# A change to a kernel

A Trainium2 kernel in raw Bass. Each change is traced through the code before it is run; then its result is given, and at the end why.

## The inputs

From the reference program:

~~~python
D_MODEL = 2048
BATCH = 1
SEQ = 256
DEPTH = 1
CHUNK = 64
Q_BLOCK = 128
MIX_WIDTH = D_MODEL
MLA_HEADS = 8
MLA_Q_RANK = 512
MLA_KV_RANK = 256
MLA_NOPE_DIM = 128
MLA_ROPE_DIM = 64
MLA_V_DIM = 128
FOX_HEADS = 8
FOX_HEAD_DIM = 128
D_FF = 5632
MACARON_WEIGHT = 0.5
ROPE_THETA = 10000.0
EPS = 1e-6
N_MOD = 9
FOX_WIDTH = FOX_HEADS * FOX_HEAD_DIM
IN_SIZES = (MLA_Q_RANK, MLA_KV_RANK, MLA_ROPE_DIM, FOX_WIDTH, FOX_WIDTH, FOX_WIDTH, FOX_HEADS)
IN_WIDTH = sum(IN_SIZES)
IN_OFFSETS = tuple(int(v) for v in np.cumsum(IN_SIZES)[:-1])
kernel_name = "hybrid_mla_fox_macaron_adaln_block"
_drawn_inputs = setup_inputs
def setup_inputs(seed: int = 0) -> dict:
    key = jax.random.key(seed)
    ks = jax.random.split(key, 32)
    f32 = jnp.float32
    L, D = DEPTH, D_MODEL
    def w(k, shape, fan_in, mult=1.0):
        return jax.random.normal(k, shape, f32) * (mult * fan_in ** -0.5)
    def gain(k, dim):
        return 1.0 + 0.05 * jax.random.normal(k, (L, dim), f32)
    return {
        "x": jax.random.normal(ks[0], (BATCH, SEQ, D), f32),
        "c": jax.random.normal(ks[1], (BATCH, D), f32),
        "w_ada": w(ks[2], (L, D, N_MOD * D), D, 0.5),
        "b_ada": 0.02 * jax.random.normal(ks[3], (L, N_MOD * D), f32),
        "g_ffn1_pre": gain(ks[4], D),
        "g_ffn1_post": gain(ks[5], D),
        "w1_gate": w(ks[6], (L, D, D_FF), D),
        "w1_up": w(ks[7], (L, D, D_FF), D),
        "w1_down": w(ks[8], (L, D_FF, D), D_FF),
        "g_mix_pre": gain(ks[9], D),
        "g_mix_post": gain(ks[10], D),
        "w_in": w(ks[11], (L, D, IN_WIDTH), D),
        "b_forget": jax.random.uniform(ks[12], (L, FOX_HEADS), f32, 1.0, 4.0),
        "g_q_a": gain(ks[13], MLA_Q_RANK),
        "w_uq": w(ks[14], (L, MLA_Q_RANK, MLA_HEADS * (MLA_NOPE_DIM + MLA_ROPE_DIM)), MLA_Q_RANK),
        "g_kv_a": gain(ks[15], MLA_KV_RANK),
        "w_ukv": w(ks[16], (L, MLA_KV_RANK, MLA_HEADS * (MLA_NOPE_DIM + MLA_V_DIM)), MLA_KV_RANK),
        "w_o": w(ks[17], (L, MIX_WIDTH, D), MIX_WIDTH),
        "g_ffn2_pre": gain(ks[18], D),
        "g_ffn2_post": gain(ks[19], D),
        "w2_gate": w(ks[20], (L, D, D_FF), D),
        "w2_up": w(ks[21], (L, D, D_FF), D),
        "w2_down": w(ks[22], (L, D_FF, D), D_FF),
    }
def setup_inputs(seed=0):
    import zlib
    import numpy as np
    out = dict(_drawn_inputs(seed))
    spreads = {}
    factors = {'g_ffn1_pre': 5.306,
     'g_ffn1_post': 6.992,
     'g_mix_pre': 3.447,
     'g_mix_post': 3.882,
     'g_q_a': 8.0,
     'g_kv_a': 6.447,
     'g_ffn2_pre': 5.647,
     'g_ffn2_post': 8.0}
    for name, (base, spread) in spreads.items():
        noise = np.random.default_rng([zlib.crc32(name.encode()), seed]).standard_normal(out[name].shape)
        drawn = base * np.exp(spread * noise) if base else spread * noise
        out[name] = __import__('jax').numpy.asarray(drawn.astype(out[name].dtype))
    for name, factor in factors.items():
        out[name] = (out[name] * factor).astype(out[name].dtype)
    return out
~~~

## The kernel

This version passes the check below. Parts that the changes do not touch are left out, as marked.

~~~python
from contextlib import ExitStack
import numpy as np
import concourse.bass as bass
from concourse import mybir
F32 = mybir.dt.float32
F32R = mybir.dt.float32r
BF16 = mybir.dt.bfloat16
ALU = mybir.AluOpType
ACT = mybir.ActivationFunctionType
AX_X = mybir.AxisListType.X
P = 128
SEQ = 256
TT = SEQ // P
D = 2048
KD = D // P
FF = 5632
Q_RANK, KV_RANK = 512, 256
NOPE, ROPE, DV = 128, 64, 128
HEADS = 8
CHUNK = 64
EPS = 1e-6
N_MOD = 9
IN_WIDTH = Q_RANK + KV_RANK + ROPE + 3 * HEADS * P + HEADS
NB = 512
FB = FF // NB
DB = D // NB
QK = NOPE + ROPE
MLA_SCALE = float(QK) ** -0.5
FOX_SCALE = float(P) ** -0.5
MASKED = -1e38
C_ID, C_TRI, C_ONE, C_MF, C_MM = 0, P, 2 * P, 3 * P, 4 * P
C_COS, C_SIN = 5 * P, 5 * P + TT * ROPE // 2
C_ALL = 5 * P + TT * ROPE
G_PRE = {"ffn1": 144, "mix": 176, "ffn2": 208}
G_POST = {"ffn1": 160, "mix": 192, "ffn2": 224}
G_QA, G_KV = 240, 244
V_ROWS = 246
RING = 4
def pattern(n_w, ada_after):
    seq = []
    for u in range(n_w):
        seq.append(("W", u))
        for _ in range(ada_after.count(u)):
            seq.append(("A", sum(k == "A" for k, _ in seq)))
    return seq
class Block:
    def __init__(self, at, seq, products, quarter):
        self.r, self.w, self.g, self.m = at["r"], at["w"], at["g"], at["m"]
        self.seq = seq
        self.nw = sum(k == "W" for k, _ in seq)
        self.na = len(seq) - self.nw
        self.q = at["q"] if self.na else None
        assert self.na == 8 * quarter
        at["r"] += len(seq)
        at["w"] += self.nw
        at["g"] += products
        at["m"] += bool(self.na)
        at["q"] += quarter
        self.w_end = at["w"]
    def r_of(self, u):
        return self.r + self.seq.index(("W", u))
def make_plan():
    at = dict(r=0, w=0, g=0, m=0, q=0)
    pl = {}
# ... lines 65 to 93 stand in the diff
            fills("fqk", 8, "v")
            fills("qn", 4, "a")
# ... lines 96 to 99 left out
    taken = [(o, owner[:n + 1].count(o)) for n, o in enumerate(owner)]
# ... lines 101 to 103 left out
def build(nc, A, const, out):
    pl, tp, taken = make_plan()
    ctx = ExitStack()
    with ctx:
        def sb(name, shape, dt=F32):
            return ctx.enter_context(nc.sbuf_tensor(name, shape, dt))
        def sem(name):
            return ctx.enter_context(nc.semaphore(name))
# ... lines 112 to 117 left out
        acc = sb("acc", [P, 2, NB])
        tmp = sb("tmp", [P, 2, NB])
        cst = sb("cst", [P, C_ALL])
        msk = sb("msk", [P, 3, P], BF16)
        col = sb("col", [P, V_ROWS])
        mod = sb("mod", [P, N_MOD * KD])
        a_col = sb("a_col", [P, KD])
        g_col = sb("g_col", [P, KD])
        c_col = sb("c_col", [P, 2, KD])
        ssq = sb("ssq", [P, TT, DB])
# ... lines 128 to 133 stand in the diff
        nmax = sb("nmax", [P, 2, TT])
        nbias = sb("nbias", [P, 2, TT])
        rsum = sb("rsum", [P, 2, TT])
# ... lines 137 to 140 left out
        h_hi = sb("h_hi", [P, KD, SEQ], F32R)
        with nc.sbuf_tensor("gate_ffn", [P, D], F32) as gate_ffn:
            pass
        h_lo = sb("h_lo", [P, KD, SEQ], F32R)
        with ExitStack() as mix:
            def mx(name, shape, dt=F32):
                return mix.enter_context(nc.sbuf_tensor(name, shape, dt))
# ... lines 148 to 153 left out
            kv = mx("kv", [P, TT, HEADS * (NOPE + DV)])
            qnT = mx("qnT", [P, HEADS, SEQ])
            knT = mx("knT", [P, HEADS, SEQ])
            qrT = mx("qrT", [P, HEADS, SEQ])
# ... lines 158 to 168 stand in the diff
        raw_landed = [sem(f"raw_landed{i}") for i in range(RING)]
        small_landed = sem("small_landed")
        x_landed = sem("x_landed")
        sel_landed = sem("sel_landed")
        out_stored = sem("out_stored")
# ... lines 174 to 177 left out
        t_full = sem("t_full")
        t_taken = {"v": sem("t_taken_v"), "a": sem("t_taken_a")}
        t_hi = sem("t_hi")
        h_ready = sem("h_ready")
        sum_ready = sem("sum_ready")
        mod_ready = sem("mod_ready")
        dg_ready = sem("dg_ready")
# ... lines 185 to 192 stand in the diff
        rot_ready = sem("rot_ready")
        fz_v = sem("fz_v")
        fz_a = sem("fz_a")
        cum_full = sem("cum_full")
        cum_ready = sem("cum_ready")
        score_full = sem("score_full")
        nbias_ready = sem("nbias_ready")
        exp_ready = sem("exp_ready")
        prob_ready = sem("prob_ready")
        o_full = sem("o_full")
        ohi_ready = sem("ohi_ready")
# ... lines 204 to 209 left out
        def plus(n, i, per):
            return n + i * per if per else n
# ... lines 212 to 227 stand in the diff
        @block.sync
        def _(sp):
# ... lines 230 to 256 left out
            for f, gu, down in (("1", "gu1", "down1"), ("2", "gu2", "down2")):
# ... lines 258 to 286 left out
                    stream(pl["ukv"][b], unit_of(A["w_ukv"], NB, b * NB))
                b0, b1 = pl["wo"][0], pl["wo"][1]
# ... lines 289 to 298 stand in the diff
                r, w = b.r_of(u), b.w + u
                act.wait_ge(raw_landed[r % RING], landed(r, i, per))
                if per or w >= RING:
# ... lines 302 to 329 stand in the diff
                    act.wait_ge(t_full, plus(t_prev, i, per_t))
                for t in range(TT):
                    ins = nc.scalar.activation(s[:, t, :], pair[b.g % 2][:, t, :], ACT.Silu)
                ins.then_inc(evac[b.g % 2], 1)
# ... lines 334 to 356 left out
            act.dma_start(y[G_QA - P:V_ROWS - P, 0, P:2 * P], const["gains_a"]).then_inc(small_landed, 16)
            act.dma_start(fz[:, 0, 0, :], A["b_forget"].rearrange("(o h) -> o h", o=1).to_broadcast([P, HEADS])).then_inc(small_landed, 16)
            act.wait_ge(small_landed, SMALL)
# ... lines 360 to 365 stand in the diff
                hi_unit(first, 0)
                hi_unit(first, 1)
# ... lines 368 to 374 stand in the diff
                    hi_unit(first, u)
                with act.Fori(0, FB - 1) as i:
# ... lines 377 to 389 left out
                for n, b in enumerate(pl[down]):
                    for u in range(22):
                        if n == 0 and u < 2:
                            continue
# ... lines 394 to 399 stand in the diff
                    break
                win = pl["win"]
                hi_unit(win[0], 0)
# ... lines 403 to 409 stand in the diff
                    act.wait_ge(w_used, b.w_end)
                    for t in range(TT):
                        ins = nc.scalar.activation(dst(t), pair[b.g % 2][:, t, :], ACT.Copy)
# ... lines 413 to 465 left out
                for k in range(4):
                    act.wait_ge(t_full, tp["qn"] + k + 1)
# ... lines 468 to 493 stand in the diff
                        nc.scalar.activation(probT[:, m % 2, :], tps[:, (tp["pt"] + m) % 2, 0:3 * P],
                                             ACT.Copy).then_inc(t_taken["a"], 1)
                gate_row(gate_mix, tp["gatemix"], 0, 4)
                for n, b in enumerate(wo):
                    for u in range(8):
                        if n == 0 and u < 4:
                            continue
# ... lines 501 to 506 stand in the diff
        def _(dve):
            def lo_unit(b, u, i=0, per=0, per_w=0, n=NB):
                r, w = b.r_of(u), b.w + u
# ... lines 510 to 516 stand in the diff
                dve.wait_ge(raw_landed[r % RING], landed(r, i, per))
                for k in range(2):
                    j = 2 * (a % 8) + k
                    if j == 0:
                        ins = nc.vector.tensor_scalar(acc[:, q, :], raw[:, r % RING, 0, :], c_col[:, 1, 0:1],
                                                      None, ALU.mult)
                        continue
                    if k:
                        dve.drain()
                    ins = nc.vector.scalar_tensor_tensor(acc[:, q, :], raw[:, r % RING, k, :], c_col[:, 1, j:j + 1],
                                                         acc[:, q, :], ALU.mult, ALU.add)
                ins.then_inc(raw_used, 1)
            def run(b, tasks=None, i=0, per=0, per_w=0, start=0, stop=None, n=NB):
                a = b.seq.index(("W", start)) if start else 0
                z = b.seq.index(("W", stop)) if stop else len(b.seq)
                for at in range(a, z):
                    kind, u = b.seq[at]
                    if kind == "A":
                        ada_unit(b, at, u, i, per)
                        continue
                    if tasks and u in tasks:
                        tasks[u]()
                    lo_unit(b, u, i, per, per_w, n)
            def mod_columns(b, i=0, per_q=0):
                k, c0 = DB * b.na // 8, plus(DB * b.q, i, DB * per_q)
# ... lines 542 to 551 stand in the diff
                    nc.vector.tensor_scalar(ms[:], ssq[:, :, 0], 1.0 / width, EPS, ALU.mult, ALU.add)
                dve.drain()
                nc.vector.reciprocal(inv_ms[:], ms[:]).then_inc(ms_ready, 1)
            def refine(k):
                dve.wait_ge(rstd_ready, k + 1)
                nc.vector.scalar_tensor_tensor(newton[:], rstd[:], -0.5, rstd[:], ALU.mult, ALU.mult)
# ... lines 558 to 605 stand in the diff
                dve.drain()
# ... lines 607 to 625 left out
            def lo_hid(t0, th0, c0, i=0, per_t=0):
                for k in range(2):
                    dve.wait_ge(t_hi, plus(th0 + k + 1, i, per_t))
                    nc.vector.tensor_tensor(hid_lo[:, bass.ds(c0 + 2 * k, 2), :],
                                            tps[:, (t0 + k) % 2, :].rearrange("p (c t) -> p c t", c=2),
# ... lines 631 to 640 stand in the diff
            nc.vector.tensor_copy(msk[:, 0, :], ident)
            nc.vector.tensor_copy(msk[:, 1:3, :], cst[:, C_MF:C_MF + 2 * P].rearrange("p (m q) -> p m q", m=2))
            dve.wait_ge(cols_full, 1)
            nc.vector.tensor_copy(col[:], mps[:, 1, 0:V_ROWS]).then_inc(setup, 1)
# ... lines 645 to 657 stand in the diff
                pre_v = 0 if f == "1" else 6
                lo_unit(first, 0)
                if f == "2":
# ... lines 661 to 673 stand in the diff
                        hidden(first, i, 16, 1)
# ... lines 675 to 694 left out
                for n, b in enumerate(pl[down]):
                    def last_down(n=n):
                        if n:
                            evac_y(pl[down][n - 1], k_y, n - 1, gate_ffn, fills[n - 1])
# ... lines 699 to 706 stand in the diff
                win = pl["win"]
                lo_unit(win[0], 0)
# ... lines 709 to 722 stand in the diff
                                                      None, ALU.mult)
                    ins.then_inc(evac[b.g % 2], 1)
# ... lines 725 to 731 stand in the diff
                    refine(N_KV)
                    for t in range(TT):
                        ins = nc.vector.tensor_scalar(y[:, t, Q_RANK:Q_RANK + KV_RANK], bank[:, t, 0:KV_RANK],
# ... lines 735 to 758 left out
                for n in range(1, 8):
# ... lines 760 to 764 left out
                    if n == 2:
# ... lines 766 to 774 stand in the diff
                        nc.vector.memset(krT[ROPE:P, :], 0.0)
# ... lines 776 to 801 left out
                for t in range(TT):
# ... lines 803 to 805 left out
                    rotate(q1, q2, q1, q2, c, d, [P, HEADS, half]).then_inc(rot_ready, 1)
                run(wo[0], stop=4)
                for k in range(4):
# ... lines 809 to 815 stand in the diff
                        if n >= 2:
                            dve.wait_ge(exp_ready, n - 1)
                        for t in range(TT):
                            k0, k1 = (0, P) if t == 0 else (P, 3 * P)
                            nc.vector.tensor_reduce(nmax[:, n % 2, t:t + 1], bank[:, k0:k1], AX_X, ALU.max)
                        dve.drain()
# ... lines 822 to 843 stand in the diff
                                                ALU.subtract).then_inc(o_ready, 1)
                diagonals(2, tp["gatemix"])
                diagonals(3, tp["gatemix"] + 1)
                for n, b in enumerate(wo):
                    tasks = {}
                    if n:
# ... lines 850 to 857 stand in the diff
                r, w = b.r_of(u), b.w + u
                pe.wait_ge(raw_used, plus(r + 1, i, per))
                for kk in range(2):
                    for t in range(TT):
# ... lines 862 to 867 left out
                        ins = nc.tensor.matmul(o, lo, wh, start=False, stop=last and kk == 1)
                ins.then_inc(w_used, 1)
# ... lines 870 to 881 stand in the diff
                ins.then_inc(t_full, 1)
# ... lines 883 to 895 stand in the diff
                    pe.wait_ge(mod_ready, plus(b.m, i, per_m))
                for k in range(DB * b.na // 8):
                    ins = nc.tensor.matmul(mps[:, 0, k:k + 1], acc[:, k // 4, (k % 4) * P:(k % 4 + 1) * P],
                                           ones[:, 0:1], start=True, stop=True)
                ins.then_inc(sum_ready, 1)
# ... lines 901 to 917 left out
            nc.tensor.transpose(mps[:, 1, 0:P], y[:, 0, 0:P], ident)
# ... lines 919 to 927 stand in the diff
                turn_x(tp["mod" + f], XN["ffn" + f])
# ... lines 929 to 938 stand in the diff
                last = pl[gu][-1]
# ... lines 940 to 1033 left out
                def outputs(m):
                    pe.wait_ge(t_taken["a"], taken[tp["pt"] + m][1])
                    if m >= 2:
                        pe.wait_ge(o_ready, m - 1)
                    h = m % HEADS
                    if m < HEADS:
                        v = [fv[:, t, h * P:(h + 1) * P] for t in range(TT)]
                    else:
                        v = [kv[:, t, h * 2 * P + NOPE:(h + 1) * 2 * P] for t in range(TT)]
                    pt = probT[:, m % 2, :]
                    o = mps[:, m % 2, :]
# ... lines 1045 to 1062 stand in the diff
                with pe.Fori(0, 2) as i:
                    for b in (b0, b1):
# ... lines 1065 to 1072 left out
    cst = np.zeros((P, C_ALL), np.float32)
# ... lines 1074 to 1078 left out
    half = ROPE // 2
    inv = np.float32(10000.0) ** (-np.arange(half, dtype=np.float32) / np.float32(half))
    ang = np.arange(SEQ, dtype=np.float32)[:, None] * inv[None, :].astype(np.float32)
    for at, f in ((C_COS, np.cos), (C_SIN, np.sin)):
# ... lines 1083 to 1102 left out
    cst, sel = constants()
# ... lines 1104 to 1113 left out
~~~

## The check

Each version is built for the chip and then run in the instruction-level simulator with its race detector on. The run must end, and the outputs must be finite and agree with the reference within bounds. A version can fail by a data race, a semaphore race, a deadlock, NaN or inf, wrong values, a read of memory that it has not written, or a refusal by the build. The simulator fills memory that was never written with NaN and refuses most reads of bytes that still belong to an earlier tile. The race detector takes semaphore waits and drains, with what follows from them, as order. Queue order serves between TensorE's matmuls and transposes, except in the row-tile case below; on another engine it does not order a compute instruction's write after an earlier compute instruction's read, whatever the distance. It also counts as data races, when nothing orders them, two engines on one PSUM bank and 32-partition quadrant, reads included; two matmuls from different row tiles of one tiling mode into one bank and quadrant; and two Pool instructions in which different Q7 cores both read or both write the same 16 partitions, the cores being counted from each operand's start partition. A wait on an engine's compute instruction covers its earlier compute instructions. Most reads of SBUF or PSUM bytes last written under another tensor's name are refused, padding included.

## Change 1, to the kernel above

~~~diff
--- before.py
+++ after.py
@@ -65,29 +65,30 @@
     pl["pre"] = [Block(at, pattern_ada(16), 0, 2) for _ in range(4)]
     gu_ada = pattern(16, [4, 5, 7, 8, 10, 11, 13, 14])
     gu = pattern(16, [])
-    pl["gu1"] = [Block(at, gu_ada, 2, 1) for _ in range(FB)]
+    gu_ada0 = pattern(16, list(range(8, 16)))
+    pl["gu1"] = [Block(at, gu_ada if b else gu_ada0, 2, 1) for b in range(FB)]
     pl["down1"] = [Block(at, pattern(22, list(range(5, 21))), 1, 2) for _ in range(DB)]
     win_ada = pattern(8, [3, 4, 4, 5, 5, 6, 6, 7])
-    pl["win"] = [Block(at, win_ada if b in (0, 1, 6, 7) else pattern(8, []), 1, int(b in (0, 1, 6, 7)))
+    pl["win"] = [Block(at, win_ada if b in (1, 5, 6, 7) else pattern(8, []), 1, int(b in (1, 5, 6, 7)))
                  for b in range(8)]
     pl["uq"] = [Block(at, pattern(2, []), 1, 0) for _ in range(3)]
     pl["ukv"] = [Block(at, pattern(1, []), 1, 0) for _ in range(4)]
     pl["wo"] = [Block(at, win_ada, 1, 1) for _ in range(DB)]
-    pl["gu2"] = [Block(at, gu_ada if b == 0 else gu, 2, int(b == 0)) for b in range(FB)]
+    pl["gu2"] = [Block(at, gu_ada0 if b == 0 else gu, 2, int(b == 0)) for b in range(FB)]
     pl["down2"] = [Block(at, pattern(22, []), 1, 0) for _ in range(DB)]
     assert at["q"] == N_MOD * DB
     tp, owner = {}, []
     def fills(name, n, by):
         tp[name] = len(owner)
-        owner.extend(by * n)
+        owner.extend((by * n)[:n])
     for f in ("1", "2"):
-        fills("mod" + f, 8, "v")
+        fills("mod" + f, 8, "va")
         fills("hid" + f, 2 * (FB - 1), "v")
         fills("gate" + f, 2, "a")
         fills("hidlast" + f, 2, "v")
         fills("gateb" + f, 2, "a")
         if f == "1":
-            fills("modmix", 8, "v")
+            fills("modmix", 8, "va")
             fills("qa", 2, "v")
             fills("kv", 1, "v")
             fills("kpe", 1, "v")
@@ -128,6 +129,7 @@
         ms = sb("ms", [P, TT])
         inv_ms = sb("inv_ms", [P, TT])
         newton = sb("newton", [P, TT])
+        warm = sb("warm", [P, 1])
         rstd = sb("rstd", [P, TT])
         kpe = sb("kpe", [P, 2, TT, ROPE])
         fz = sb("fz", [P, 5, TT, HEADS])
@@ -158,11 +160,11 @@
             krT = mx("krT", [P, SEQ])
             sel = mx("sel", [P, HEADS, P])
             cumT = mx("cumT", [P, SEQ])
-            prob = mx("prob", [P, 2, 3 * P])
-            probT = mx("probT", [P, 2, 3 * P])
         hid_hi = sb("hid_hi", [P, FF // P, SEQ], F32R)
         hid_lo = sb("hid_lo", [P, FF // P, SEQ], F32R)
         gate_mix = kv[:, 0, :]
+        prob = y[:, 0, 0:4 * 3 * P].rearrange("p (n k) -> p n k", n=4)
+        probT = y[:, 1, 0:2 * 3 * P].rearrange("p (n k) -> p n k", n=2)
         pair = [ctx.enter_context(nc.psum_tensor(f"pair{i}", [P, TT, NB], F32)) for i in range(2)]
         tps = ctx.enter_context(nc.psum_tensor("tps", [P, 2, NB], F32))
         mps = ctx.enter_context(nc.psum_tensor("mps", [P, 2, NB], F32))
@@ -185,8 +187,10 @@
         sq_ready = sem("sq_ready")
         ms_ready = sem("ms_ready")
         rstd_ready = sem("rstd_ready")
+        ref_ready = sem("ref_ready")
         x_ready = sem("x_ready")
         xn_ready = sem("xn_ready")
+        xn_ready_a = sem("xn_ready_a")
         cols_full = sem("cols_full")
         setup = sem("setup")
         c_ready = sem("c_ready")
@@ -212,16 +216,17 @@
         N_X0, N_Y1, N_X1, N_QA, N_KV, N_YM, N_XM, N_Y2 = range(8)
         SQ = {}
         n_sq = 0
-        for k, n in ((N_X0, 8), (N_Y1, 8), (N_X1, 8), (N_QA, 2), (N_KV, 2), (N_YM, 8), (N_XM, 8), (N_Y2, 8)):
+        for k, n in ((N_X0, 4), (N_Y1, 8), (N_X1, 4), (N_QA, 2), (N_KV, 2), (N_YM, 8), (N_XM, 4), (N_Y2, 8)):
             SQ[k] = n_sq
             n_sq += n
-        XN = {"ffn1": 0, "mix": 4, "ffn2": 8}
+        XN = {"ffn1": 0, "mix": 2, "ffn2": 4}
         HR = {"ffn1": 0, "mix": 8, "qa": 16, "kv": 18, "ffn2": 19}
         TH = {}
         n_th = 0
         for k, n in (("mod1", 8), ("hid1", 2 * FB), ("modmix", 8), ("qa", 2), ("kv", 1), ("mod2", 8), ("hid2", 2 * FB)):
             TH[k] = n_th
             n_th += n
+        XB = D // 2
         DG = {"ffn1": 0, "mix": 4, "ffn2": 8}
         N_ATT = 2 * HEADS
         block = ctx.enter_context(nc.Block())
@@ -289,10 +294,11 @@
                 with sp.Fori(0, 2) as i:
                     stream(b0, unit_of(A["w_o"], NB, i * (2 * NB)), i, 2 * len(b0.seq), 2)
                     stream(b1, unit_of(A["w_o"], NB, i * (2 * NB) + NB), i, 2 * len(b0.seq), 2)
-            for t in range(TT):
-                sp.wait_ge(x_ready, 8 * 2 + 4 * (t + 1))
-                sp.dma_start(out[t * P:(t + 1) * P, :], x[:, t, :]).then_inc(out_stored, 16)
-            sp.wait_ge(out_stored, 16 * TT)
+            for n in range(4):
+                t, c = n // 2, slice(n % 2 * XB, (n % 2 + 1) * XB)
+                sp.wait_ge(x_ready, 4 * 2 + n + 1)
+                sp.dma_start(out[t * P:(t + 1) * P, c], x[:, t, c]).then_inc(out_stored, 16)
+            sp.wait_ge(out_stored, 16 * 4)
         @block.scalar
         def _(act):
             def hi_unit(b, u, i=0, per=0, per_w=0, n=NB):
@@ -302,28 +308,53 @@
                     act.wait_ge(w_used, plus(w - RING + 1, i, per_w))
                 nc.scalar.activation(w_hi[:, w % RING, :, 0:n], raw[:, r % RING, :, 0:n], ACT.Copy).then_inc(hi_ready, 1)
             def square_x(k):
-                for t in range(TT):
-                    for b in range(DB):
-                        n = 4 * t + b
-                        if k == N_X0:
-                            if n % 4 == 0:
-                                act.wait_ge(x_landed, 16 * TT)
-                        else:
-                            act.wait_ge(x_ready, 8 * {N_X1: 0, N_XM: 1}[k] + n + 1)
+                for n in range(4):
+                    t, c = n // 2, slice(n % 2 * XB, (n % 2 + 1) * XB)
+                    if k == N_X0:
+                        act.wait_ge(x_landed, 16 * TT)
+                    else:
+                        act.wait_ge(x_ready, 4 * {N_X1: 0, N_XM: 1}[k] + n + 1)
+                    place = tmp if n % 2 and k != N_X0 else s
+                    if n >= 2 or k == N_X0:
                         act.drain()
-                        nc.scalar.activation(s[:, t, :], x[:, t, b * NB:(b + 1) * NB], ACT.Square,
-                                             accum_out=ssq[:, t, b:b + 1]).then_inc(sq_ready, 1)
+                    nc.scalar.activation(place[:, :, :].rearrange("p a b -> p (a b)"), x[:, t, c], ACT.Square,
+                                         accum_out=ssq[:, t, n % 2:n % 2 + 1]).then_inc(sq_ready, 1)
+            def warm_root():
+                nc.scalar.activation(warm[:], cst[:, C_ONE:C_ONE + 1], ACT.Sqrt)
+            def normalise_tile1(k):
+                act.wait_ge(ref_ready, k + 1)
+                for h in range(2):
+                    c = slice(h * XB, (h + 1) * XB)
+                    nc.scalar.activation(y[:, 1, c], x[:, 1, c], ACT.Copy, scale=rstd[:, 1:2]).then_inc(xn_ready_a, 1)
             def root(k):
                 act.wait_ge(ms_ready, k + 1)
                 nc.scalar.activation(rstd[:], inv_ms[:], ACT.Sqrt).then_inc(rstd_ready, 1)
-            def hi_mod(t0, dst, n_pieces, between=None):
+            def hi_piece(cp, dst):
+                nc.scalar.activation(dst[:, 2 * cp:2 * cp + 2, :],
+                                     tmp[:, cp % 2, :].rearrange("p (c t) -> p c t", c=2),
+                                     ACT.Copy).then_inc(t_hi, 1)
+            def hi_mod(t0, dst, n_pieces):
                 for cp in range(n_pieces):
-                    if between is not None and cp in (2, 4, 6):
+                    act.wait_ge(t_taken["v"], taken[t0 + cp][1])
+                    hi_piece(cp, dst)
+            def modulate(name, h0, v, between):
+                t0 = tp[name]
+                for cp in range(8):
+                    if cp in (2, 4, 6):
                         between(cp // 2 + 1)
-                    act.wait_ge(t_taken["v"], taken[t0 + cp][1])
-                    nc.scalar.activation(dst[:, 2 * cp:2 * cp + 2, :],
-                                         tmp[:, cp % 2, :].rearrange("p (c t) -> p c t", c=2),
-                                         ACT.Copy).then_inc(t_hi, 1)
+                    if cp % 2:
+                        if cp > 1:
+                            act.wait_ge(h_ready, h0 + cp - 1)
+                        act.wait_ge(t_full, t0 + cp + 1)
+                        for c in range(2):
+                            k, half = 2 * cp + c, slice(c * SEQ, (c + 1) * SEQ)
+                            ins = nc.scalar.activation(tmp[:, 1, half], tps[:, (t0 + cp) % 2, half], ACT.Identity,
+                                                       bias=mod[:, v * KD + k:v * KD + k + 1], scale=a_col[:, k:k + 1])
+                        ins.then_inc(t_taken["a"], 1)
+                        act.wait_ge(t_taken["a"], taken[t0 + cp][1])
+                    else:
+                        act.wait_ge(t_taken["v"], taken[t0 + cp][1])
+                    hi_piece(cp, h_hi)
             def silu(b, i=0, per_w=0, per_g=0, t_prev=None, per_t=0):
                 act.wait_ge(w_used, plus(b.w + 8, i, per_w))
                 if t_prev is not None:
@@ -360,6 +391,8 @@
             nc.scalar.activation(c_col[:, 1, :], c_col[:, 0, :], ACT.Silu).then_inc(c_ready, 1)
             square_x(N_X0)
             root(N_X0)
+            act.wait_ge(cols_full, 1)
+            normalise_tile1(N_X0)
             for f, gu, down in (("1", "gu1", "down1"), ("2", "gu2", "down2")):
                 first, second = pl[gu][0], pl[gu][1]
                 per, t0 = len(second.seq), tp["hid" + f]
@@ -368,7 +401,8 @@
                 if f == "2":
                     square_x(N_XM)
                     root(N_XM)
-                hi_mod(tp["mod" + f], h_hi, 8, lambda u: hi_unit(first, u))
+                    normalise_tile1(N_XM)
+                modulate("mod" + f, HR["ffn" + f], 0 if f == "1" else 6, lambda u: hi_unit(first, u))
                 for u in range(5, 16):
                     if u == 12:
                         silu(first)
@@ -394,6 +428,7 @@
                         if u == 4 and n:
                             square_y(pl[down][n - 1], k_y, n - 1)
                         hi_unit(b, u)
+                warm_root()
                 square_y(pl[down][-1], k_y, DB - 1)
                 root(k_y)
                 if f == "2":
@@ -403,7 +438,8 @@
                 hi_unit(win[0], 1)
                 square_x(N_X1)
                 root(N_X1)
-                hi_mod(tp["modmix"], h_hi, 8, lambda u: hi_unit(win[0], u))
+                normalise_tile1(N_X1)
+                modulate("modmix", HR["mix"], 3, lambda u: hi_unit(win[0], u))
                 for u in range(5, 8):
                     hi_unit(win[0], u)
                 def stage(b, dst):
@@ -468,26 +504,29 @@
                     nc.scalar.activation(qnT[:, 2 * k:2 * k + 2, :],
                                          tps[:, (tp["qn"] + k) % 2, :].rearrange("p (c t) -> p c t", c=2),
                                          ACT.Copy).then_inc(t_taken["a"], 1)
-                o_hi = lambda n: (n + HEADS) % N_ATT
-                for n in range(N_ATT + 3):
-                    if n >= 3:
-                        m = n - 3
+                for n in range(1, N_ATT + 6):
+                    m = n - 6
+                    if m >= 0:
                         act.wait_ge(o_full, m + 1)
-                        nc.scalar.activation(h_hi[:, o_hi(m), :], mps[:, m % 2, 0:SEQ], ACT.Copy).then_inc(ohi_ready, 1)
-                    if n < N_ATT:
-                        scale = FOX_SCALE if n < HEADS else MLA_SCALE
-                        sb_n = pair[(n % 4) // 2][:, n % 2, :]
-                        act.wait_ge(nbias_ready, n + 1)
-                        if n >= 2:
-                            act.wait_ge(t_full, tp["pt"] + n - 1)
+                        nc.scalar.activation(h_hi[:, (m + HEADS) % N_ATT, :], mps[:, m % 2, 0:SEQ],
+                                             ACT.Copy).then_inc(ohi_ready, 1)
+                    m = n - 1
+                    if m < N_ATT:
+                        scale = FOX_SCALE if m < HEADS else MLA_SCALE
+                        bank = pair[(m % 4) // 2][:, m % 2, :]
+                        act.wait_ge(nbias_ready, m + 1)
+                        if m >= 2:
+                            act.wait_ge(prob_ready, m - 1)
+                        if m >= 4:
+                            act.wait_ge(t_full, tp["pt"] + m - 3)
                         for t in range(TT):
                             k0, k1 = (0, P) if t == 0 else (P, 3 * P)
-                            ins = nc.scalar.activation(prob[:, n % 2, k0:k1], sb_n[:, k0:k1], ACT.Exp,
-                                                       bias=nbias[:, n % 2, t:t + 1], scale=scale,
-                                                       accum_out=rsum[:, n % 2, t:t + 1])
+                            ins = nc.scalar.activation(prob[:, m % 4, k0:k1], bank[:, k0:k1], ACT.Exp,
+                                                       bias=nbias[:, m % 2, t:t + 1], scale=scale,
+                                                       accum_out=rsum[:, m % 2, t:t + 1])
                         ins.then_inc(exp_ready, 1)
-                    if 2 <= n < N_ATT + 2:
-                        m = n - 2
+                    m = n - 4
+                    if 0 <= m < N_ATT:
                         act.wait_ge(t_full, tp["pt"] + m + 1)
                         if m >= 2:
                             act.wait_ge(o_full, m - 1)
@@ -501,6 +540,7 @@
                         if u == 4 and n:
                             square_y(wo[n - 1], N_YM, n - 1)
                         hi_unit(b, u)
+                warm_root()
                 square_y(wo[-1], N_YM, DB - 1)
                 root(N_YM)
         @block.vector
@@ -510,7 +550,7 @@
                 dve.wait_ge(hi_ready, plus(w + 1, i, per_w))
                 nc.vector.tensor_tensor(w_lo[:, w % RING, :, 0:n], raw[:, r % RING, :, 0:n],
                                         w_hi[:, w % RING, :, 0:n], ALU.subtract).then_inc(raw_used, 1)
-            def ada_unit(b, n, a, i=0, per=0):
+            def ada_unit(b, n, a, i=0, per=0, acc=acc):
                 r, q = b.r + n, a // 8
                 if a % 8:
                     dve.drain()
@@ -542,10 +582,10 @@
                 dve.wait_ge(sum_ready, plus(b.m + 1, i, int(per_q > 0)))
                 nc.vector.tensor_tensor(mod[:, bass.ds(c0, k)], mps[:, 0, 0:k], col[:, bass.ds(c0, k)],
                                         ALU.add).then_inc(mod_ready, 1)
-            def power(k, n_sq, width, columns):
-                dve.wait_ge(sq_ready, SQ[k] + n_sq)
+            def power(k, width, columns):
+                dve.wait_ge(sq_ready, SQ[k] + TT * columns)
                 if columns > 1:
-                    nc.vector.tensor_reduce(ms[:], ssq[:], AX_X, ALU.add)
+                    nc.vector.tensor_reduce(ms[:], ssq[:, :, 0:columns], AX_X, ALU.add)
                     dve.drain()
                     nc.vector.tensor_scalar(ms[:], ms[:], 1.0 / width, EPS, ALU.mult, ALU.add)
                 else:
@@ -558,48 +598,50 @@
                 dve.drain()
                 nc.vector.tensor_tensor(newton[:], newton[:], ms[:], ALU.mult)
                 dve.drain()
-                nc.vector.scalar_tensor_tensor(rstd[:], newton[:], 1.5, rstd[:], ALU.add, ALU.mult)
+                nc.vector.scalar_tensor_tensor(rstd[:], newton[:], 1.5, rstd[:], ALU.add, ALU.mult).then_inc(ref_ready, 1)
                 dve.drain()
             def update_x(k):
                 refine(k)
-                for t in range(TT):
-                    for b in range(DB):
-                        c = slice(b * NB, (b + 1) * NB)
-                        nc.vector.scalar_tensor_tensor(x[:, t, c], y[:, t, c], rstd[:, t:t + 1], x[:, t, c],
-                                                       ALU.mult, ALU.add).then_inc(x_ready, 1)
-            def normalise_x(k):
+                for n in range(4):
+                    t, c = n // 2, slice(n % 2 * XB, (n % 2 + 1) * XB)
+                    nc.vector.scalar_tensor_tensor(x[:, t, c], y[:, t, c], rstd[:, t:t + 1], x[:, t, c],
+                                                   ALU.mult, ALU.add).then_inc(x_ready, 1)
+            def normalise_tile0(k):
                 refine(k)
                 for h in range(2):
-                    for t in range(TT):
-                        c = slice(h * D // 2, (h + 1) * D // 2)
-                        nc.vector.tensor_scalar(y[:, t, c], x[:, t, c], rstd[:, t:t + 1], None,
-                                                ALU.mult).then_inc(xn_ready, 1)
-            def modulate(name, th, dst_hi, dst_lo, gain, shift, n_pieces, between=None):
+                    c = slice(h * XB, (h + 1) * XB)
+                    nc.vector.tensor_scalar(y[:, 0, c], x[:, 0, c], rstd[:, 0:1], None, ALU.mult).then_inc(xn_ready, 1)
+            def lo_piece(th, cp, dst_hi, dst_lo):
+                dve.wait_ge(t_hi, TH[th] + cp + 1)
+                nc.vector.tensor_tensor(dst_lo[:, 2 * cp:2 * cp + 2, :],
+                                        tmp[:, cp % 2, :].rearrange("p (c t) -> p c t", c=2),
+                                        dst_hi[:, 2 * cp:2 * cp + 2, :], ALU.subtract).then_inc(h_ready, 1)
+            def scale_piece(t0, cp, gain, shift):
+                dve.drain()
+                dve.wait_ge(t_full, t0 + cp + 1)
+                for c in range(2):
+                    k, half = 2 * cp + c, slice(c * SEQ, (c + 1) * SEQ)
+                    out, bank = tmp[:, cp % 2, half], tps[:, (t0 + cp) % 2, half]
+                    if shift is None:
+                        ins = nc.vector.tensor_scalar(out, bank, gain[:, k:k + 1], None, ALU.mult)
+                    else:
+                        ins = nc.vector.tensor_scalar(out, bank, gain[:, k:k + 1], shift[:, k:k + 1],
+                                                      ALU.mult, ALU.add)
+                ins.then_inc(t_taken["v"], 1)
+            def modulate(name, shift, between):
                 t0 = tp[name]
-                def lo(cp):
-                    dve.wait_ge(t_hi, TH[th] + cp + 1)
-                    nc.vector.tensor_tensor(dst_lo[:, 2 * cp:2 * cp + 2, :],
-                                            tmp[:, cp % 2, :].rearrange("p (c t) -> p c t", c=2),
-                                            dst_hi[:, 2 * cp:2 * cp + 2, :], ALU.subtract).then_inc(h_ready, 1)
+                scale_piece(t0, 0, a_col, shift)
+                lo_piece(name, 0, h_hi, h_lo)
+                for cp in range(2, 8, 2):
+                    between(cp // 2 + 1)
+                    scale_piece(t0, cp, a_col, shift)
+                    lo_piece(name, cp - 1, h_hi, h_lo)
+                    lo_piece(name, cp, h_hi, h_lo)
+                lo_piece(name, 7, h_hi, h_lo)
+            def scale_and_split(name, dst_hi, dst_lo, gain, n_pieces):
                 for cp in range(n_pieces):
-                    if between is not None and cp in (2, 4, 6):
-                        between(cp // 2 + 1)
-                    dve.wait_ge(t_full, t0 + cp + 1)
-                    if cp == 0 or cp >= 2:
-                        dve.drain()
-                    for c in range(2):
-                        k = 2 * cp + c
-                        half = slice(c * SEQ, (c + 1) * SEQ)
-                        if shift is None:
-                            ins = nc.vector.tensor_scalar(tmp[:, cp % 2, half], tps[:, (t0 + cp) % 2, half],
-                                                          gain[:, k:k + 1], None, ALU.mult)
-                        else:
-                            ins = nc.vector.tensor_scalar(tmp[:, cp % 2, half], tps[:, (t0 + cp) % 2, half],
-                                                          gain[:, k:k + 1], shift[:, k:k + 1], ALU.mult, ALU.add)
-                    ins.then_inc(t_taken["v"], 1)
-                    if cp:
-                        lo(cp - 1)
-                lo(n_pieces - 1)
+                    scale_piece(tp[name], cp, gain, None)
+                    lo_piece(name, cp, dst_hi, dst_lo)
             def gain_columns(v, pre):
                 nc.vector.scalar_tensor_tensor(a_col[:], mod[:, (v + 1) * KD:(v + 2) * KD], 1.0,
                                                col[:, pre:pre + KD], ALU.add, ALU.mult)
@@ -631,10 +673,10 @@
                                             hid_hi[:, bass.ds(c0 + 2 * k, 2), :],
                                             ALU.subtract).then_inc(t_taken["v"], 1)
             def evac_y(b, k, blk, gate, gate_fill):
-                dve.wait_ge(sq_ready, SQ[k] + 2 * (blk + 1))
                 dve.wait_ge(t_taken["a"], taken[gate_fill][1])
                 c = slice(blk * NB, (blk + 1) * NB)
                 for t in range(TT):
+                    dve.wait_ge(sq_ready, SQ[k] + 2 * blk + t + 1)
                     ins = nc.vector.tensor_tensor(y[:, t, c], pair[b.g % 2][:, t, :], gate[:, c], ALU.mult)
                 ins.then_inc(evac[b.g % 2], 1)
             dve.wait_ge(small_landed, SMALL)
@@ -645,13 +687,15 @@
             dve.wait_ge(setup, 1)
             dve.wait_ge(c_ready, 1)
             pre = pl["pre"]
-            run(pre[0])
-            mod_columns(pre[0])
-            power(N_X0, 8, D, DB)
-            normalise_x(N_X0)
-            with dve.Fori(0, 3) as i:
-                run(pre[1], None, i, 16)
-                mod_columns(pre[1], i, 2)
+            for e, b in enumerate(pre):
+                for n in range(16):
+                    ada_unit(b, n, n, acc=tmp if e % 2 else acc)
+                if e == 0:
+                    power(N_X0, D, 2)
+                    normalise_tile0(N_X0)
+                else:
+                    mod_columns(pre[e - 1])
+            mod_columns(pre[-1])
             for f, gu, down in (("1", "gu1", "down1"), ("2", "gu2", "down2")):
                 first, second = pl[gu][0], pl[gu][1]
                 per, t0, th = len(second.seq), tp["hid" + f], TH["hid" + f]
@@ -661,13 +705,13 @@
                     update_x(N_YM)
                     lo_unit(first, 1)
                     mod_columns(pl["wo"][-1])
-                    power(N_XM, 8, D, DB)
-                    normalise_x(N_XM)
+                    power(N_XM, D, 2)
+                    normalise_tile0(N_XM)
                 else:
                     lo_unit(first, 1)
                 dve.drain()
                 shift = gain_columns(pre_v, G_PRE["ffn" + f])
-                modulate("mod" + f, "mod" + f, h_hi, h_lo, a_col, shift, 8, lambda u: run(first, start=u, stop=u + 1))
+                modulate("mod" + f, shift, lambda u: run(first, start=u, stop=u + 1))
                 run(first, start=5)
                 with dve.Fori(0, FB - 1) as i:
                     def last_block():
@@ -699,8 +743,8 @@
                             if pl[down][n - 1].na:
                                 mod_columns(pl[down][n - 1])
                     run(b, {4: last_down}, start=2 if n == 0 else 0)
+                power(k_y, D, DB)
                 evac_y(pl[down][-1], k_y, DB - 1, gate_ffn, fills[-1])
-                power(k_y, 8, D, DB)
                 if f == "2":
                     update_x(k_y)
                     break
@@ -709,14 +753,14 @@
                 update_x(N_Y1)
                 lo_unit(win[0], 1)
                 mod_columns(pl["down1"][-1])
-                power(N_X1, 8, D, DB)
-                normalise_x(N_X1)
+                power(N_X1, D, 2)
+                normalise_tile0(N_X1)
                 shift = gain_columns(3, G_PRE["mix"])
-                modulate("modmix", "modmix", h_hi, h_lo, a_col, shift, 8, lambda u: run(win[0], start=u, stop=u + 1))
+                modulate("modmix", shift, lambda u: run(win[0], start=u, stop=u + 1))
                 run(win[0], start=5)
                 def take_qa():
                     b = win[0]
-                    power(N_QA, 2, Q_RANK, 1)
+                    power(N_QA, Q_RANK, 1)
                     refine(N_QA)
                     for t in range(TT):
                         ins = nc.vector.tensor_scalar(y[:, t, 0:Q_RANK], pair[b.g % 2][:, t, :], rstd[:, t:t + 1],
@@ -725,7 +769,7 @@
                 def take_kv():
                     b = win[1]
                     bank = pair[b.g % 2]
-                    power(N_KV, 2, KV_RANK, 1)
+                    power(N_KV, KV_RANK, 1)
                     nc.vector.tensor_copy(kpe[:, 0], bank[:, :, KV_RANK:KV_RANK + ROPE])
                     nc.vector.tensor_tensor(fz[:, 1], bank[:, :, KV_RANK + ROPE:KV_RANK + ROPE + HEADS],
                                             fz[:, 0, 0:1, :].to_broadcast([P, TT, HEADS]), ALU.add)
@@ -766,9 +810,9 @@
                         tasks[4] = take_kv
                     run(win[n], tasks, n=KV_RANK + ROPE + HEADS if n == 1 else NB)
                     if n == 1:
-                        modulate("qa", "qa", qa_hi, qa_lo, col[:, G_QA:G_QA + 4], None, 2)
+                        scale_and_split("qa", qa_hi, qa_lo, col[:, G_QA:G_QA + 4], 2)
                     if n == 2:
-                        modulate("kv", "kv", ka_hi, ka_lo, col[:, G_KV:G_KV + 2], None, 1)
+                        scale_and_split("kv", ka_hi, ka_lo, col[:, G_KV:G_KV + 2], 1)
                         rotate(kpe[:, 0, :, 0:half], kpe[:, 0, :, half:], kpe[:, 1, :, 0:half], kpe[:, 1, :, half:],
                                cos, sin, [P, TT, half]).then_inc(rot_ready, 1)
                     if n == 3:
@@ -809,7 +853,7 @@
                     copy_fill(tp["kn"] + k, knT[:, 2 * k:2 * k + 2, :])
                 for k in range(4):
                     copy_fill(tp["qr"] + k, qrT[0:ROPE, 2 * k:2 * k + 2, :], ROPE)
-                for n in range(N_ATT + 3):
+                for n in range(N_ATT + 6):
                     if n < N_ATT:
                         bank = pair[(n % 4) // 2][:, n % 2, :]
                         dve.wait_ge(score_full, n + 1)
@@ -822,22 +866,22 @@
                         nc.vector.tensor_scalar(nbias[:, n % 2, :], nmax[:, n % 2, :],
                                                 -(FOX_SCALE if n < HEADS else MLA_SCALE), None,
                                                 ALU.mult).then_inc(nbias_ready, 1)
-                    if 1 <= n < N_ATT + 1:
-                        m = n - 1
+                    m = n - 2
+                    if 0 <= m < N_ATT:
                         dve.wait_ge(exp_ready, m + 1)
                         nc.vector.reciprocal(rinv[:, m % 2, :], rsum[:, m % 2, :])
                         dve.drain()
                         for t in range(TT):
                             k0, k1 = (0, P) if t == 0 else (P, 3 * P)
-                            ins = nc.vector.tensor_scalar(prob[:, m % 2, k0:k1], prob[:, m % 2, k0:k1],
+                            ins = nc.vector.tensor_scalar(prob[:, m % 4, k0:k1], prob[:, m % 4, k0:k1],
                                                           rinv[:, m % 2, t:t + 1], None, ALU.mult)
                         ins.then_inc(prob_ready, 1)
-                    if n == N_ATT:
+                    if n == N_ATT + 2:
                         gate_columns(5, G_POST["mix"], 1.0)
                         diagonals(0, 0, True)
                         diagonals(1, 0, True)
-                    if n >= 3:
-                        m = n - 3
+                    m = n - 6
+                    if 0 <= m < N_ATT:
                         o = (m + HEADS) % N_ATT
                         dve.wait_ge(ohi_ready, m + 1)
                         nc.vector.tensor_tensor(h_lo[:, o, :], mps[:, m % 2, 0:SEQ], h_hi[:, o, :],
@@ -850,8 +894,8 @@
                         tasks[3] = lambda n=n: mod_columns(wo[n - 1])
                         tasks[4] = lambda n=n: evac_y(wo[n - 1], N_YM, n - 1, gate_mix, tp["gatemix"] + n - 1)
                     run(b, tasks, start=4 if n == 0 else 0)
+                power(N_YM, D, DB)
                 evac_y(wo[-1], N_YM, DB - 1, gate_mix, tp["gatemix"] + DB - 1)
-                power(N_YM, 8, D, DB)
         @block.tensor
         def _(pe):
             def unit(b, u, lhs_hi, lhs_lo, k0, g, first, last, i=0, per=0, per_w=0, n=NB):
@@ -870,12 +914,13 @@
             def bank_free(g, i=0, per_g=0):
                 if per_g or g >= 2:
                     pe.wait_ge(evac[g % 2], plus(g // 2, i, per_g))
-            def fill_free(n, i=0, per_t=0):
+            def fill_free(n):
                 if n >= 2:
                     who, count = taken[n - 2]
-                    pe.wait_ge(t_taken[who], plus(count, i, per_t))
-            def transposes(n, parts, i=0, per_t=0):
-                fill_free(n, i, per_t)
+                    pe.wait_ge(t_taken[who], count)
+            def transposes(n, parts, free=True):
+                if free:
+                    fill_free(n)
                 for k, src in enumerate(parts):
                     rows = src.shape[1]
                     ins = nc.tensor.transpose(tps[0:rows, n % 2, k * P:(k + 1) * P], src, ident)
@@ -883,13 +928,13 @@
             def turn_x(n, k):
                 for cp in range(8):
                     if cp % 4 == 0:
-                        pe.wait_ge(xn_ready, k + 2 + 2 * (cp // 4))
+                        pe.wait_ge(xn_ready, k + 1 + cp // 4)
+                        pe.wait_ge(xn_ready_a, k + 1 + cp // 4)
                     transposes(n + cp, [y[:, t, c * P:(c + 1) * P] for c in (2 * cp, 2 * cp + 1) for t in range(TT)])
-            def turn_s(n, i=0, per_t=0):
+            def turn_s(n, free=True):
                 for k in range(2):
-                    transposes(n + k, [s[:, t, c * P:(c + 1) * P] for c in (2 * k, 2 * k + 1) for t in range(TT)],
-                               i, per_t)
-            def sum_columns(b, i=0, per=0, per_m=0):
+                    transposes(n + k, [s[:, t, c * P:(c + 1) * P] for c in (2 * k, 2 * k + 1) for t in range(TT)], free)
+            def sum_columns(b, i=0, per=0, per_m=0, acc=acc):
                 last_a = b.r + max(n for n, (kind, _) in enumerate(b.seq) if kind == "A")
                 pe.wait_ge(raw_used, plus(last_a + 1, i, per))
                 if per_m or b.m:
@@ -919,9 +964,8 @@
             rest = V_ROWS - P
             nc.tensor.transpose(mps[:, 1, P:V_ROWS], y[0:rest, 0, P:2 * P], cst[0:rest, 0:rest]).then_inc(cols_full, 1)
             pre = pl["pre"]
-            sum_columns(pre[0])
-            with pe.Fori(0, 3) as i:
-                sum_columns(pre[1], i, 16, 1)
+            for e, b in enumerate(pre):
+                sum_columns(b, acc=tmp if e % 2 else acc)
             for f, gu, down in (("1", "gu1", "down1"), ("2", "gu2", "down2")):
                 first, second = pl[gu][0], pl[gu][1]
                 per, t0 = len(second.seq), tp["hid" + f]
@@ -929,10 +973,12 @@
                 gate_up(first, ready=HR["ffn" + f])
                 if first.na:
                     sum_columns(first)
+                pe.wait_ge(t_taken["a"], taken[t0 - 1][1])
                 with pe.Fori(0, FB - 1) as i:
                     def turn_last():
                         pe.wait_ge(evac[(first.g + 1) % 2], (first.g + 1) // 2 + 1 + i)
-                        turn_s(t0, i, 2)
+                        pe.wait_ge(t_taken["v"], taken[t0 - 2][1] + i * 2)
+                        turn_s(t0, False)
                     gate_up(second, i, per, 16, 1, after=turn_last)
                     if second.na:
                         sum_columns(second, i, per, 1)
@@ -1045,18 +1091,18 @@
                     nc.tensor.matmul(o[:, 0:P], v[0], pt[:, 0:P], start=True, stop=True)
                     nc.tensor.matmul(o[:, P:SEQ], v[0], pt[:, P:2 * P], start=True, stop=False)
                     nc.tensor.matmul(o[:, P:SEQ], v[1], pt[:, 2 * P:3 * P], start=False, stop=True).then_inc(o_full, 1)
-                for n in range(N_ATT + 2):
+                for n in range(N_ATT + 5):
                     if n < N_ATT:
                         if n == HEADS:
                             who, count = taken[tp["qr"] + 3]
                             pe.wait_ge(t_taken[who], count)
                         scores(n)
-                    if 1 <= n < N_ATT + 1:
-                        m = n - 1
+                    m = n - 3
+                    if 0 <= m < N_ATT:
                         pe.wait_ge(prob_ready, m + 1)
-                        transposes(tp["pt"] + m, [prob[:, m % 2, k * P:(k + 1) * P] for k in range(3)])
-                    if n >= 2:
-                        outputs(n - 2)
+                        transposes(tp["pt"] + m, [prob[:, m % 4, k * P:(k + 1) * P] for k in range(3)])
+                    if n >= 5:
+                        outputs(n - 5)
                 gate_rows(tp["gatemix"], DG["mix"], 4)
                 pe.wait_ge(o_ready, N_ATT)
                 b0, b1 = wo[0], wo[1]
~~~

### Trace

1. Hunks in order.
- Plan: `gu_ada0` puts the A units of gu1[0] and gu2[0] after W8..W15. The win ada blocks become 1, 5, 6, 7. Fill owners alternate v/a for mod1, modmix and mod2.
- Buffers: new `warm`. `prob` (4 slots) and `probT` (2 slots) become views of `y`.
- Semaphores: new `ref_ready` and `xn_ready_a`. Tables `SQ` and `XN` and constant `XB` are resized.
- SP: the output goes in four pieces.
- Act: `square_x` works on 1024-wide halves in `s`/`tmp`; `warm_root`, `normalise_tile1` and a modulate share are new; the attention lags change.
- DVE: `ada_unit` takes its accumulator as an argument; `power`, `update_x`, `normalise_tile0`, `modulate`, `scale_and_split` and `evac_y` change; pre is unrolled; power moves before the last evac_y; attention lags change.
- PE: turn_x, turn_s and sum_columns change, pre is unrolled, attention lags are 3 and 5.

2. Plan counts. Quarters: pre 8, gu1 11, down1 8, win 4, wo 4, gu2 1, sum 36 = 9*4, so the assert holds. `gu_ada0` has 24 entries like `gu_ada`, so r advances equally; the Fori bodies use block 1, and blocks 1..10 are alike. `run(first, start=5)` ends at `len(b.seq)` and includes the last A. Vectors 3 and 4 (q12..19) end in down1[0], before `gain_columns(3,...)`. The streaming loops and the win mod_columns tasks are left out; gu2 already had an odd first block.

3. Is `(by * n)[:n]` right? "va"*8 cut to 8 gives v a v a v a v a; one letter gives n letters. The fill before hid (t0-1) is "a" and t0-2 is "v". In the PE loop, trip 0 needs both: the wait before Fori takes "a", and `taken[t0 - 2][1] + i * 2` takes "v". Trip 1 asks v+2, the two hid fills of trip 0; trip 9 asks v+18. Both banks are free each time.

4. Pre on DVE. e=0 fills `acc`. e=1 fills `tmp`, then mod_columns(pre[0]) waits sum_ready 1. e=2 rewrites `acc`, which PE has read by then. e=3 rewrites `tmp` after sum_ready 2. PE for e=1 waits mod_ready 1, which DVE gives after the e=1 ada units; those need nothing from PE. The next `tmp` writer follows mod_columns(pre[-1]), sum_ready 4. `square_x(N_X0)` writes only `s`, so `tmp` has no second writer here.

5. Square sums. N_X0, N_X1 and N_XM give 4 increments; `TT * columns` = 4, and the reduce reads `ssq[:, :, 0:2]`, the two columns written. y sums use 8, QA and KV 2. For N_X1, n=0 uses `s`, n=1 `tmp`, n=2 and n=3 drain first. Could PE still read `tmp` or `s`? The x_ready wait follows update_x, which follows the gate and down work through evac_y's waits. x_ready goes 4 per update: X1 waits 1..4, XM 5..8, the store 9..12, and out_stored ends at 64.

6. rstd. refine runs once for each k from 0 to 7 in order, so `ref_ready` k+1 names exactly refine k. Act reads `rstd[:, 1:2]` only after it. The next write of rstd is root(k+1), after ms_ready, which DVE gives after sq_ready from later act work; that closes the act read before its own write. `y[:, 1, c]`: for N_X0 `cols_full` is waited on; later, ref_ready follows update_x's reads of y. PE waits both xn counts: 1 and 2, then 3 and 4, then 5 and 6, as XN 0, 2, 4 gives.

7. Copy with a [P,1] scale: the Trainium skill (ScalarE: Activation LUTs) states that scale and bias may be per-partition pointer operands. Identity takes both, reads PSUM and writes fp32 SBUF. The builder's own rule for Copy with such a scale is not shown.

8. Modulate. DVE does 0, 2, 4, 6; act 1, 3, 5, 7. Does act read `a_col` before gain_columns? At cp=0 it waits `t_taken["v"]`, incremented after gain_columns. Act's cp=1 write of `tmp[:, 1]`: t_full t0+2 covers PE's earlier sums. cp=3 waits h_ready h0+2, pieces 0 and 1 subtracted; cp=7 waits h0+6, pieces through 5. Its hi_piece waits on its own count, so its read follows its write. DVE: scale 2, lo 1, lo 2; lo 1 needs t_hi 2, given before act's cp=2. Act cp=3 needs lo 1, which DVE reaches after scale 2, needing fill 2 (freed by v fill 0) and hi_unit 2 (issued at act cp=2). At cp=6 hi_unit(4) needs PE unit 0, after turn_x; fill 7 needs fill 5 taken, done at act cp=5. No cycle. Even and odd fills occupy different tps banks.

9. evac_y reads bank t after sq count 2*blk+t+1, while act may square bank t+1; each t has its own 2 KiB bank. The body of square_y is left out; its total was already two per block. With power moved ahead, update_x's refine has drains between evac_y's y writes and their read.

10. Attention hazards. `y[:, 0, 0:1536]` and `y[:, 1, 0:768]` fit in 2048 columns and keep the name y. First exp: nbias_ready 1 follows all DVE copy_fills through qr, hence PE's transposes before them, so older y reads are done. exp m waits prob_ready m-1 (rsum slot m-2 consumed) and, from m=4, t_full for m-4 (prob slot free). m=4 waits pt+1; m=15 waits pt+12. The probT copy m waits o_full m-1. nbias n waits exp_ready n-1. rinv and nmax are reused two trips later, with drains between. evac_y of wo[0] follows ohi_ready 16, so PE has finished with prob and probT.

11. Attention deadlock. At trip n PE needs exp n-4, normalised n-3 (DVE trip n-1), copy n-5 (act trip n-1) and o_ready n-6 (lo n-7, DVE trip n-1). Act trip n needs out n-6 and transpose n-4 (PE trip n-1), nbias n-1 and prob n-3 (DVE trip n-1). DVE trip n needs scores n, exp n-2, and ohi n-6 at the start of act trip n. Each need points to an earlier trip or earlier in the same one. Ends: DVE n=21 lo 15; act n=21 ohi 15; PE n=18 transposes 15, n=20 outputs 15. The waits inside scores are left out; banks n%4 are unchanged.

12. Diagonals move to n=18; their buffer is left out, and PE reads it after its loop. `warm_root` reads `cst`, loaded long before. The mix scope shrinks by 6144 bytes and `warm` is tiny; no space total can be formed.

13. Weighing: no fault follows from the printed lines. The riskiest new access is prob/probT over `y`, closed by `t_full, tp["pt"] + m - 3`, the nbias_ready chain and ohi_ready before evac_y. What remains are the left-out bodies of square_y, scores and diagonals. The forecast is a pass.

Verdict before the run: it passes the check (chance of passing: 83 in 100).

### Result

The version passed the check.

## Why change 1 passed

A near version deadlocked:

~~~text
DeadlockException: Deadlock detected!
simulate(): machine quiescent with 15 timeline(s) still parked — deadlock:
  The program has branches, so an instruction said to be still to come may never run.
  Core 0: ACT is stuck at I-3135 (Activation, kernel.py:511): o_full (Sem140) is 16 and must be >= 17. Everything found on this core that adds to it has run; PE I-9170 (Matmult, kernel.py:1093) is the last in program order.
  Core 0: PL is stuck at I-10711 (EventSemaphore): barrier_Pool_Activation_PE_DVE_SP_gather (Sem96) is 0 and must be >= 4. SP I-10708 (Drain, just after kernel.py:300) would add 1, but comes 279 instructions after I-10834, where SP is stuc
~~~

From that version to this one:

~~~diff
--- before.py
+++ after.py
@@ -505,5 +505,5 @@
                                          tps[:, (tp["qn"] + k) % 2, :].rearrange("p (c t) -> p c t", c=2),
                                          ACT.Copy).then_inc(t_taken["a"], 1)
-                for n in range(1, N_ATT + 7):
+                for n in range(1, N_ATT + 6):
                     m = n - 6
                     if m >= 0:
@@ -854,5 +854,5 @@
                 for k in range(4):
                     copy_fill(tp["qr"] + k, qrT[0:ROPE, 2 * k:2 * k + 2, :], ROPE)
-                for n in range(N_ATT + 7):
+                for n in range(N_ATT + 6):
                     if n < N_ATT:
                         bank = pair[(n % 4) // 2][:, n % 2, :]
~~~

The attention loops on three engines now run with lags of up to six heads, so no tail may wait for a head past the last. PE calls `outputs(n - 5)` for n = 5 to 20 in `range(N_ATT + 5)`, which is heads 0 to 15 and 16 increments of `o_full`. Act's store branch is guarded only by `if m >= 0:` with `m = n - 6`, so the loop bound is its only upper limit. `for n in range(1, N_ATT + 6)` ends at n = 21, m = 15, and asks for `o_full` 16, which is the final count.

The near version ran act to n = 22. That gives m = 16 and `act.wait_ge(o_full, m + 1)` asks for 17. The message says the same: `o_full` is 16 and must be >= 17, and every instruction found that adds to it has run. The barrier stall on PL follows from act never arriving, likely through SP.

The DVE bound was also one too large, but its branch is guarded by `0 <= m < N_ATT`, so from the code its extra trip issues nothing. The deciding rule is in the code and the message: a wait must not ask for more increments than the program makes.

The trace in hindsight. The forecast was right. Step 11 decided it: it gave the last trips as act n = 21 with head 15 and PE n = 20 with outputs 15, and both recount correctly against the printed loops. It did not remark that act's branch has no upper guard. One slip in step 1 bears on nothing else: `XB` is not resized but is a new constant. 

The pass settles for the simulator the doubt in step 7 about Copy with a per-partition scale, the unprinted space total in step 12, and the left-out bodies on which steps 2, 9, 11 and 12 leaned: streaming, `square_y`, `scores` and `diagonals`. No chip run is shown.

To carry over. When a software-pipelined loop over several engines gets a new lag, compute the last trip of each engine and compare the highest wait value with the total increments, above all in a branch guarded only from below.
